# Transformer layer step: FFNs, paged attention, causal convolution, and gated embedding projection

A Trainium2 kernel in Tile, and a series of changes to it. Each change is traced through the code, then its result is given.

The kernel takes 256 prompt rows and 32 sample rows through a gated FFN, a mixing stage with forget-gated attention and a short convolution, a second FFN and a gated embedding projection. `build` collects closures in `steps`; `run_steps` loads weights and cache pages ahead into eight `raw` slots, and each `pair` chunk splits weights into `whi` and `wlo` halves and multiplies them on PE into `mm` banks. Sample attention reads cache pages in `k_round` and `v_round`, which `between` interleaves with projection chunks at numbered marks. Work queued by `defer` is emitted by `run_deferred()` in the middle of a later chunk, or at a forced call between chunks. Semaphores come from tracked reads and writes, and a slot of a tag is reused only after the last access of the tile that held it.

## The inputs

The reference program's inputs, by name, type and shape:

~~~text
x_prompt: float32 [1, 256, 2048]
x_sample: float32 [8, 4, 2048]
p_prompt: float32 [1, 1, 256, 256]
p_sample: float32 [1, 8, 4, 256]
cache_k: float32 [1, 80, 128, 8, 128]
cache_v: float32 [1, 80, 128, 8, 128]
cache_logf: float32 [1, 80, 128, 8]
state_conv: float32 [1, 8, 2, 1024]
page_table: int32 [8, 8]
norm_ffn1: float32 [1, 2048]
w_ffn1_gate: float32 [1, 2048, 5632]
w_ffn1_up: float32 [1, 2048, 5632]
w_ffn1_down: float32 [1, 5632, 2048]
norm_mix: float32 [1, 2048]
w_in: float32 [1, 2048, 6152]
b_f: float32 [1, 8]
conv_w: float32 [1, 3, 1024]
norm_conv_out: float32 [1, 1024]
norm_attn_out: float32 [1, 1024]
w_out: float32 [1, 2048, 2048]
norm_ffn2: float32 [1, 2048]
w_ffn2_gate: float32 [1, 2048, 5632]
w_ffn2_up: float32 [1, 2048, 5632]
w_ffn2_down: float32 [1, 5632, 2048]
norm_ple: float32 [1, 2048]
w_ple_gate: float32 [1, 2048, 2048]
w_ple_proj: float32 [1, 256, 2048]
norm_final: float32 [2048]
~~~

## The kernel

This version passes the check below.

~~~python
from contextlib import ExitStack
import numpy as np
import concourse.bass as bass
import concourse.tile as tile
from concourse import mybir
F32 = mybir.dt.float32
F32R = mybir.dt.float32r
I32 = mybir.dt.int32
AF = mybir.ActivationFunctionType
ALU = mybir.AluOpType
AX = mybir.AxisListType
PSUM = bass.MemoryType.PSUM
DRAM = bass.MemoryType.DRAM
P = 128
D = 2048
KT = D // P
SEQ = 256
DB = 8
DT = 4
NS = DB * DT
NT = SEQ + NS
DFF = 5632
NH = 8
CB = 8
PAGES = 8
PLE = 256
EPS = 1e-6
SCALE = P ** -0.5
NEG = -1e30
UE = 2 + SEQ + DB * 6
RAW = 8
HALVES = 5
CONST_COLS = {}
def constants():
    rows = np.arange(P)
    b, h, t = rows // 32, rows % 32 // 4, rows % 4
    parts = []
    def put(name, a):
        a = np.asarray(a, np.float32)
        full = np.zeros((P, a.shape[1]), np.float32)
        full[: a.shape[0]] = a
        at = sum(x.shape[1] for x in parts)
        CONST_COLS[name] = (a.shape[0], at, at + a.shape[1])
        parts.append(full)
    put("ident", np.eye(P))
    put("ones", np.ones((P, NT)))
    put("meancol", np.full((P, 1), 1.0 / D))
    put("iota", rows[:, None])
    put("headmask", h[:, None] == np.arange(NH)[None])
    put("tri", np.where(np.arange(P)[None] <= rows[:, None], 0.0, NEG))
    cb, ct = np.arange(NS) // DT, np.arange(NS) % DT
    for g in range(2):
        own = (cb[None] == (b + 4 * g)[:, None])
        put(f"newmask{g}", np.where(own & (ct[None] <= t[:, None]), 0.0, NEG))
        put(f"newself{g}", own & (ct[None] == t[:, None]))
    put("tri32", (cb[:, None] == cb[None]) & (ct[:, None] <= ct[None]))
    pb, pg = np.arange(64) // PAGES, np.arange(64) % PAGES
    put("tri64", (pb[:, None] == pb[None]) & (pg[:, None] < pg[None]))
    put("sel64", pb[:, None] == cb[None])
    put("headsel", np.arange(NH)[:, None] == h[None])
    return np.concatenate(parts, 1)
def build(nc, tc, ctx, A, O):
    def pool(name, bufs=1, to=ctx, **k):
        return to.enter_context(tc.tile_pool(name=name, bufs=bufs, reuse_waits="tile", **k))
    v, s, g, pe, sy = nc.vector, nc.scalar, nc.gpsimd, nc.tensor, nc.sync
    cst = pool("cst")
    xp = pool("xp")
    rawp = pool("rawp", RAW)
    wsp = pool("wsp", HALVES)
    drp = pool("drp", space=DRAM)
    ps = pool("ps", 1, space=PSUM)
    def bank(tag, bufs):
        return ps.tile([P, 512], F32, name=tag, tag=tag, bufs=bufs)
    def mmbank():
        return bank("mm", 3)
    spare = {"tags": [("kt", 2), ("va", 2)], "at": 0}
    def ktbank():
        names = [n for n, c in spare["tags"] for _ in range(c)]
        spare["at"] += 1
        n = names[spare["at"] % len(names)]
        return bank(n, dict(spare["tags"])[n])
    cols = A["consts"].shape[1]
    C = cst.tile([P, cols], F32, name="consts")
    h = cst.tile([P, KT, NT], F32, name="h")
    def const(name):
        r, a, b = CONST_COLS[name]
        return C[:r, a:b]
    ident = const("ident")
    gT = cst.tile([P, 120], F32, name="gT")
    G = {}
    def load_gains(names, at, eng):
        rows = sum(A[n].shape[0] for n in names) // P
        t = W["xs" if at == 0 else "f1"][0].tile([rows, P], F32, name=f"gn{at}", bufs=1)
        r = 0
        for name in names:
            n = A[name].shape[0] // P
            d = eng.dma_start(t[r:r + n, :], A[name].rearrange("(k p) -> k p", p=P))
            if eng is sy:
                tc.keep_in_program_order(d)
            G[name] = at + r
            r += n
        return t, at
    def turn_gains(t, at):
        b = ktbank()
        r = t.shape[0]
        pe.transpose(b[:, :r], t, ident[:r, :r])
        v.tensor_copy(gT[:, at:at + r], b[:, :r])
    def gain(name, k):
        a = G[name] + k
        return gT[:, a:a + 1]
    bf = cst.tile([NH, 1], F32, name="bf")
    wf = cst.tile([P, KT, NH], F32, name="wf")
    pidx = cst.tile([64, 1], I32, name="pidx")
    ptb = cst.tile([P, 64], I32, name="ptb")
    idx = cst.tile([P, 64], I32, name="idx")
    def small_loads():
        for to, src in ((bf, A["b_f"].rearrange("(h o) -> h o", o=1)),
                        (wf, A["w_in"][:, 6144:6152].rearrange("(k p) c -> p k c", p=P)),
                        (pidx, A["page_table"].rearrange("b (g o) -> (b g) o", o=1)),
                        (ptb, A["page_table"].rearrange("b g -> (b g)").partition_broadcast(P))):
            tc.keep_in_program_order(sy.dma_start(to, src))
        v.tensor_scalar(idx, ptb, float(P), const("iota"), ALU.mult, ALU.add)
    rs = cst.tile([P, NT], F32, name="rs")
    acc = cst.tile([P, NT], F32, name="acc")
    acc2 = cst.tile([P, NT], F32, name="acc2")
    ones = const("ones")
    diag = cst.tile([P, NT], F32, name="diag")
    n0, n1, n2 = (cst.tile([P, 3], F32, name=f"n{i}") for i in range(3))
    v.memset(n0, 1.0)
    def inv_rms(squares, width):
        m = ktbank()
        for j in range(2):
            pe.matmul(m[:, j:j + 1], squares[:, j * P:j * P + P], const("meancol"), start=True, stop=True)
        pe.matmul(m[:NS, 2:3], squares[:, SEQ:], const("meancol"), start=True, stop=True)
        v.tensor_scalar(n0[:, 0:2], m[:, 0:2], float(D // width), EPS, ALU.mult, ALU.add)
        v.tensor_scalar(n0[:NS, 2:3], m[:NS, 2:3], float(D // width), EPS, ALU.mult, ALU.add)
        s.activation(n1, n0, AF.Sqrt)
        v.reciprocal(n2, n1)
        v.scalar_tensor_tensor(n1, n2, -0.5, n0, ALU.mult, ALU.mult)
        v.tensor_tensor(n1, n1, n2, ALU.mult)
        v.scalar_tensor_tensor(n2, n1, 1.5, n2, ALU.add, ALU.mult)
        return n2
    def norm_scale(out, squares, width):
        r = inv_rms(squares, width)
        b = ktbank()
        for j, n in enumerate((P, P, NS)):
            c = slice(j * P, j * P + n)
            v.tensor_scalar(diag[:n, c], ident[:n, :n], r[:n, j:j + 1], None, ALU.mult)
            pe.matmul(b[:, c], ones[:n, :P], diag[:n, c], start=True, stop=True)
        v.tensor_copy(out, b[:, :NT])
    def split(hi, lo, x, gcol):
        s.activation(hi, x, AF.Copy, scale=gcol)
        v.scalar_tensor_tensor(lo, x, gcol, hi.bitcast(F32), ALU.mult, ALU.subtract)
    X = {}
    def new_x():
        X["hi"] = xp.tile([P, KT, NT], F32R, name="xh", tag="xh")
        X["lo"] = xp.tile([P, KT, NT], F32R, name="xl", tag="xl")
    def make_x(k, gname, work):
        split(X["hi"][:, k, :], X["lo"][:, k, :], h[:, k, :], gain(gname, k))
        squares(k, work)
    def squares(k, work):
        if k == 0:
            s.activation(acc, h[:, k, :], AF.Square)
        else:
            sq = work.tile([P, NT], F32, name="sq", tag="sq", bufs=2)
            s.activation(sq, h[:, k, :], AF.Square)
            (v if k >= KT - 2 else g).tensor_tensor(acc, acc, sq, ALU.add)
    steps = []
    items = []
    state = dict(loaded=0, split=0, used=0, halves_used=0, chunk=0)
    def load_upto(n):
        while state["loaded"] < min(n, len(items)):
            it = items[state["loaded"]]
            if it["kind"] == "w":
                t = rawp.tile([P, it["nk"], 256], F32, name="wraw", tag="raw")
                d = sy.dma_start(t, it["src"].rearrange("(k p) c -> p k c", p=P))
                if state["used"] < 24:
                    tc.keep_in_program_order(d)
            else:
                t = rawp.tile([P, NH * P], F32, name="page", tag="raw")
                g.indirect_dma_start(out=t, out_offset=None, in_=it["src"],
                                     in_offset=bass.IndirectOffsetOnAxis(ap=idx[:, it["j"]:it["j"] + 1], axis=0))
            it["tile"] = t
            state["loaded"] += 1
    halves = []
    def split_upto(n):
        while state["split"] < min(n, len(halves)):
            it, j = halves[state["split"]]
            if "tile" not in it:
                return
            x = it["tile"][:, j:j + 2, :]
            hi = wsp.tile([P, 2, 256], F32R, name="whi", tag="whi")
            lo = wsp.tile([P, 2, 256], F32R, name="wlo", tag="wlo")
            s.activation(hi, x, AF.Copy)
            v.tensor_tensor(lo, x, hi.bitcast(F32), ALU.subtract)
            it["parts"][j] = (hi, lo)
            state["split"] += 1
    def weight(src, k0, nk, c0):
        return dict(kind="w", src=src[k0 * P:(k0 + nk) * P, c0:c0 + 256], nk=nk, parts={})
    def page(src, j):
        return dict(kind="p", src=src, j=j)
    def pair(src, c0, kts, act, evac, k_of=lambda k: k):
        st = {}
        out = []
        chunks = [kts[i:i + 4] for i in range(0, len(kts), 4)]
        for ci, ks in enumerate(chunks):
            it = weight(src, ks[0], len(ks), c0)
            def fn(ci=ci, ks=ks, it=it):
                if ci == 0:
                    st["ps"] = [mmbank(), mmbank()]
                last = ci == len(chunks) - 1
                split_upto(state["halves_used"] + HALVES)
                state["chunk"] += 1
                for b in range(2):
                    if b == 1:
                        run_deferred()
                    o = st["ps"][b][:, :NT]
                    for j, k in enumerate(ks):
                        hi, lo = it["parts"][j // 2 * 2]
                        w = slice(b * P, b * P + P)
                        xh, xl = act(k_of(k))
                        f = ci == 0 and j == 0
                        l = last and j == len(ks) - 1
                        pe.matmul(o, hi[:, j % 2, w], xh, start=f, stop=False)
                        pe.matmul(o, hi[:, j % 2, w], xl, start=False, stop=False)
                        pe.matmul(o, lo[:, j % 2, w], xh, start=False, stop=l)
                    if last:
                        evac(b, o)
                state["halves_used"] += len(ks) // 2
            out.append(([it], fn))
        return out
    def run_steps():
        for its, _ in steps:
            items.extend(its)
            for it in its:
                if it["kind"] == "w":
                    halves.extend((it, j) for j in range(0, it["nk"], 2))
        for its, fn in steps:
            load_upto(state["used"] + RAW)
            fn()
            state["used"] += len(its)
    def do(fn):
        steps.append(([], fn))
    deferred = []
    def defer(fn, chunks=1):
        deferred.append((state["chunk"] + chunks, fn))
    def run_deferred(force=False):
        due = [d for d in deferred if force or d[0] <= state["chunk"]]
        for d in due:
            deferred.remove(d)
        for _, fn in due:
            fn()
    def xact(k):
        return X["hi"][:, k, :], X["lo"][:, k, :]
    def ffn(wg, wu, wd, nextgain, work):
        npairs = DFF // 256
        groups = [range(0, 3), range(3, 6)] + [range(p, p + 4) for p in range(6, npairs, 4)]
        H = {}
        for gi, grp in enumerate(groups):
            def start():
                H["hi"] = work().tile([P, 8, NT], F32R, name="hh", tag="hh", bufs=2)
                H["lo"] = work().tile([P, 8, NT], F32R, name="hl", tag="hl", bufs=2)
            do(start)
            for pi, pr in enumerate(grp):
                sg = {}
                def gate(b, o, sg=sg):
                    w = work()
                    t = w.tile([P, NT], F32, name="tg", tag="tg", bufs=2)
                    v.tensor_tensor(t, o, rs, ALU.mult)
                    u = w.tile([P, NT], F32, name="sg", tag="sg", bufs=2)
                    s.activation(u, t, AF.Silu)
                    r = w.tile([P, NT], F32, name="sr", tag="sr", bufs=3)
                    g.tensor_tensor(r, u, rs, ALU.mult)
                    sg[b] = r
                def up(b, o, sg=sg, pi=pi):
                    t = work().tile([P, NT], F32, name="hd", tag="hd", bufs=2)
                    v.tensor_tensor(t, o, sg[b], ALU.mult)
                    k = 2 * pi + b
                    s.activation(H["hi"][:, k, :], t, AF.Copy)
                    v.tensor_tensor(H["lo"][:, k, :], t, H["hi"][:, k, :].bitcast(F32), ALU.subtract)
                steps.extend(pair(wg, pr * 256, list(range(KT)), xact, gate))
                steps.extend(pair(wu, pr * 256, list(range(KT)), xact, up))
            k0 = grp[0] * 2
            nb = 2 * len(grp)
            lastg = gi == len(groups) - 1
            for ob in range(KT // 2):
                def down(b, o, ob=ob, lastg=lastg):
                    k = 2 * ob + b
                    v.scalar_tensor_tensor(h[:, k, :], o, 0.5, h[:, k, :], ALU.mult, ALU.add)
                    if lastg:
                        if k == 0:
                            new_x()
                        make_x(k, nextgain, work())
                steps.extend(pair(wd, ob * 256, list(range(k0, k0 + nb)),
                                  lambda k: (H["hi"][:, k, :], H["lo"][:, k, :]), down, k_of=lambda k, k0=k0: k - k0))
        do(lambda: defer(lambda: norm_scale(rs, acc, D), 2))
    W = {}
    def opened(name, side="left"):
        st = ExitStack()
        W[name] = (pool(name, to=st, side=side), st)
    def closed(name):
        W.pop(name)[1].close()
    def x_load(c):
        xs = W["xs"][0]
        cs = slice(c * 256, c * 256 + 256)
        xa = xs.tile([P, 2, 256], F32, name="xa", tag="xa", bufs=8)
        xb = xs.tile([NS, 256], F32, name="xb", tag="xb", bufs=8)
        tc.keep_in_program_order(sy.dma_start(xa, A["x_prompt"][:, cs].rearrange("(j p) c -> p j c", p=P)))
        tc.keep_in_program_order(sy.dma_start(xb, A["x_sample"][:, cs]))
        return xa, xb
    def x_turn(k):
        xa, xb = xin[k // 2]
        w = slice(k % 2 * P, k % 2 * P + P)
        t = ktbank()
        pe.transpose(t[:, 0:P], xa[:, 0, w], ident)
        pe.transpose(t[:, P:2 * P], xa[:, 1, w], ident)
        pe.transpose(t[:, 2 * P:NT], xb[:, w], ident[:NS, :NS])
        v.tensor_copy(h[:, k, :], t[:, :NT])
        split(X["hi"][:, k, :], X["lo"][:, k, :], h[:, k, :], gain("norm_ffn1", k))
    def x_squares(c):
        for k in range(4 * c, 4 * c + 4):
            squares(k, W["xs"][0])
    new_x()
    opened("xs", "right")
    do(lambda: opened("f1"))
    ffn(A["w_ffn1_gate"], A["w_ffn1_up"], A["w_ffn1_down"], "norm_mix", lambda: W["f1"][0])
    do(lambda: closed("f1"))
    def first(i, c):
        run = steps[i][1]
        def fn():
            for k in range(4 * c, 4 * c + 4):
                x_turn(k)
            if c < 3:
                run()
                x_squares(c)
            else:
                x_squares(c)
                norm_scale(rs, acc, D)
                run()
                closed("xs")
        steps[i] = (steps[i][0], fn)
    for c in range(4):
        first(2 + c, c)
    def later_loads():
        t = load_gains(["norm_mix", "norm_ffn2", "norm_ple", "norm_final", "norm_conv_out", "norm_attn_out", "conv_w"], 16, sy)
        turn_gains(*t)
        small_loads()
    steps.insert(60, ([], later_loads))
    warm = cst.tile([P, 1], F32, name="warm")
    v.memset(warm, 1.0)
    s.activation(warm, warm, AF.Sqrt)
    a, b = CONST_COLS["ident"][1:]
    s.dma_start(C[:, a:b], A["consts"][:, a:b])
    g1 = load_gains(["norm_ffn1"], 0, s)
    for its, _ in steps[2:6]:
        items.extend(its)
    xin = []
    for c in range(4):
        xin.append(x_load(2 * c))
        xin.append(x_load(2 * c + 1))
        load_upto(c + 1)
    items.clear()
    tc.keep_in_program_order(sy.dma_start(C[:, b:], A["consts"][:, b:]))
    turn_gains(*g1)
    M = {}
    q, k_, za, zc = [None] * NH, [None] * NH, [None] * NH, [None] * CB
    def ttile(i, dt, name):
        return W["tq"][0].tile([P, NT], dt, name=name, tag=f"t{i}")
    FS = drp.tile([DB, NH, PAGES, P], F32, name="FS")
    FP = drp.tile([NH, SEQ], F32, name="FP")
    def fsplit():
        fp = W["fp"][0]
        wfh = fp.tile([P, KT, NH], F32R, name="wfh")
        wfl = fp.tile([P, KT, NH], F32R, name="wfl")
        s.activation(wfh, wf, AF.Copy)
        v.tensor_tensor(wfl, wf, wfh.bitcast(F32), ALU.subtract)
        wh = fp.tile([P, KT, P], F32R, name="wh")
        wl = fp.tile([P, KT, P], F32R, name="wl")
        v.tensor_copy(wh.rearrange("p k (r c) -> p k r c", c=NH), wfh.bitcast(F32).unsqueeze(2).to_broadcast([P, KT, 16, NH]))
        v.tensor_copy(wl.rearrange("p k (r c) -> p k r c", c=NH), wfl.bitcast(F32).unsqueeze(2).to_broadcast([P, KT, 16, NH]))
        M["wf"] = wh, wl
    def fgate():
        fp = W["fp"][0]
        wh, wl = M["wf"]
        fps = mmbank()
        for k in range(KT):
            xh, xl = xact(k)
            pe.matmul(fps[:, :NT], wh[:, k, :], xh, start=k == 0, stop=False)
            pe.matmul(fps[:, :NT], wh[:, k, :], xl, start=False, stop=False)
            pe.matmul(fps[:, :NT], wl[:, k, :], xh, start=False, stop=k == KT - 1)
        def t8(name):
            return fp.tile([NH, NT], F32, name=name)
        z, a, e, u, L, m = (t8(n) for n in ("fz", "fa", "fe", "fu", "fL", "fm"))
        v.tensor_tensor(z, fps[:NH, :NT], rs[:NH, :], ALU.mult)
        v.tensor_scalar(z, z, bf, None, ALU.add)
        v.scalar_tensor_tensor(a, z, -1.0, z, ALU.mult, ALU.max)
        s.activation(e, a, AF.Exp, scale=-1.0)
        v.tensor_scalar(u, e, 1.0, None, ALU.add)
        s.activation(L, u, AF.Ln)
        v.tensor_scalar(m, u, 1.0, None, ALU.subtract)
        v.tensor_tensor(e, e, m, ALU.subtract)
        v.reciprocal(u, u)
        v.tensor_tensor(e, e, u, ALU.mult)
        v.tensor_tensor(L, L, e, ALU.add)
        v.tensor_scalar(z, z, 0.0, None, ALU.min)
        lf = t8("lf")
        v.tensor_tensor(lf, z, L, ALU.subtract)
        FT = fp.tile([NH, SEQ], F32, name="FT")
        v.tensor_tensor_scan(FT, ones[:NH, :SEQ], lf[:, :SEQ], 0.0, ALU.mult, ALU.add)
        g.dma_start(FP, FT)
        defer(lambda: f_natural(lf, FT), 2)
    def f_past():
        fp = W["fp"][0]
        lp = fp.tile([64, P, NH], F32, name="lp")
        g.indirect_dma_start(out=lp.rearrange("p t h -> p (t h)"), out_offset=None, in_=A["cache_logf"],
                             in_offset=bass.IndirectOffsetOnAxis(ap=pidx[:, 0:1], axis=0))
        cum = fp.tile([64, NH, P], F32, name="cum")
        for i in range(NH):
            v.tensor_tensor_scan(cum[:, i, :], ones[:64, :P], lp[:, :, i], 0.0, ALU.mult, ALU.add)
        tot = fp.tile([64, NH], F32, name="tot")
        v.tensor_copy(tot, cum[:, :, P - 1])
        M["tot"] = tot
        def prefix():
            pp = ktbank()
            pe.matmul(pp[:64, :NH], const("tri64"), tot, start=True, stop=True)
            pre = fp.tile([64, NH], F32, name="pre")
            v.tensor_copy(pre, pp[:64, :NH])
            for i in range(NH):
                v.tensor_scalar(cum[:, i, :], cum[:, i, :], pre[:, i:i + 1], None, ALU.add)
            for b in range(DB):
                g.dma_start(FS[b].rearrange("h g t -> g h t"), cum[b * PAGES:(b + 1) * PAGES])
        defer(prefix)
    def f_natural(lf, FT):
        fp = W["fp"][0]
        np_ = ktbank()
        nat = cst.tile([P, 40], F32, name="nat")
        for j in range(2):
            pe.transpose(np_[:, j * NH:j * NH + NH], lf[:, j * P:j * P + P], ident[:NH, :NH])
            pe.transpose(np_[:, 16 + j * NH:16 + j * NH + NH], FT[:, j * P:j * P + P], ident[:NH, :NH])
        pe.transpose(np_[:NS, 32:40], lf[:, SEQ:], ident[:NH, :NH])
        v.tensor_copy(nat[:, :32], np_[:, :32])
        v.tensor_copy(nat[:NS, 32:40], np_[:NS, 32:40])
        g.dma_start(O["logf_prompt"].rearrange("(j p) h -> p j h", p=P), nat[:, :16].rearrange("p (j h) -> p j h", h=NH))
        g.dma_start(O["logf_sample"], nat[:NS, 32:40])
        M["nat"] = nat
        def f_new():
            pn = ktbank()
            pe.matmul(pn[:NS, :NH], const("tri32"), nat[:NS, 32:40], start=True, stop=False)
            pe.matmul(pn[:NS, :NH], const("sel64"), M["tot"], start=False, stop=True)
            Fn = fp.tile([NS, NH], F32, name="Fn")
            v.tensor_copy(Fn, pn[:NS, :NH])
            defer(lambda: f_turn(Fn))
        def f_turn(Fn):
            pt = ktbank()
            pe.transpose(pt[:NH, :NS], Fn, ident[:NS, :NS])
            FnT = fp.tile([NH, NS], F32, name="FnT")
            v.tensor_copy(FnT, pt[:NH, :NS])
            defer(lambda: f_rows(FnT))
        def f_rows(FnT):
            px = ktbank()
            pe.matmul(px[:, :NS], const("headsel"), FnT, start=True, stop=True)
            Fx = fp.tile([P, NS], F32, name="Fx")
            v.tensor_copy(Fx, px[:, :NS])
            M["newbias"], M["Fq"] = [], []
            for gi in range(2):
                nb = cst.tile([P, NS], F32, name=f"nbias{gi}")
                v.tensor_tensor(nb, const(f"newmask{gi}"), Fx, ALU.subtract)
                d = fp.tile([P, NS], F32, name=f"fd{gi}")
                v.tensor_tensor(d, Fx, const(f"newself{gi}"), ALU.mult)
                fq = cst.tile([P, 1], F32, name=f"fq{gi}")
                v.tensor_reduce(fq, d, AX.X, ALU.add)
                M["newbias"].append(nb)
                M["Fq"].append(fq)
        defer(f_new)
    def qk_evac(dst, base, scale, name):
        def fn(i):
            def evac(b, o):
                hh = 2 * i + b
                t = ttile(base + hh, F32, name)
                if scale is None:
                    v.tensor_tensor(t, o, rs, ALU.mult)
                else:
                    v.scalar_tensor_tensor(t, o, scale, rs, ALU.mult, ALU.mult)
                dst[hh] = t
            return evac
        return fn
    def natural(dst_prompt, dst_sample, src):
        t = ktbank()
        pe.transpose(t[:, 0:P], src[:, 0:P], ident)
        pe.transpose(t[:, P:2 * P], src[:, P:2 * P], ident)
        pe.transpose(t[:NS, 2 * P:3 * P], src[:, SEQ:], ident)
        v.tensor_copy(dst_prompt, t[:, :2 * P].rearrange("p (j c) -> p j c", c=P))
        v.tensor_copy(dst_sample, t[:NS, 2 * P:3 * P])
    def k_out(i):
        kp = W["kp"][0]
        kn = kp.tile([P, 2, 256], F32, name="kn", tag="kn", bufs=2)
        ks = kp.tile([NS, 256], F32, name="kns", tag="kns", bufs=2)
        for b in range(2):
            natural(kn[:, :, b * P:b * P + P], ks[:, b * P:b * P + P], k_[2 * i + b])
        c = slice(i * 256, i * 256 + 256)
        g.dma_start(O["k_prompt"][:, c].rearrange("(j p) c -> p j c", p=P), kn)
        g.dma_start(O["k_sample"][:, c], ks)
    def v_evac(i):
        def evac(b, o):
            hh = 2 * i + b
            t = W["kp"][0].tile([P, NT], F32, name="vt", tag="vt", bufs=2)
            v.tensor_tensor(t, o, rs, ALU.mult)
            def out():
                c = slice(hh * P, hh * P + P)
                natural(M["vn"][:, :, c], M["vs"][:, c], t)
                if b == 1:
                    c = slice(i * 256, i * 256 + 256)
                    g.dma_start(O["v_prompt"][:, c].rearrange("(j p) c -> p j c", p=P), M["vn"][:, :, c])
                    g.dma_start(O["v_sample"][:, c], M["vs"][:, c])
            defer(out)
        return evac
    def qpad(gi):
        M.setdefault("qp", {})
        for b in range(4):
            t = W["tq"][0].tile([P, NH, 32], F32, name=f"qp{gi}{b}", tag=f"t{24 + 4 * gi + b}")
            g.memset(t, 0.0)
            M["qp"][gi, b] = t
        for hh in range(NH):
            for b in range(4):
                v.tensor_copy(M["qp"][gi, b][:, hh, 4 * hh:4 * hh + 4],
                              q[hh][:, SEQ + 16 * gi + 4 * b:SEQ + 16 * gi + 4 * b + 4])
    def wide(slot, name):
        return W["mix"][0].tile([P, 9 * P], F32, name=name, tag=f"wide{slot}")
    def fb_load(gi):
        t = wide("ac"[gi], f"Fb{gi}")
        g.dma_start(t[:, :PAGES * P], bass.AP(tensor=FS.tensor, offset=FS.offset + gi * 4 * NH * PAGES * P,
                                              ap=[[PAGES * P, 32], [0, 4], [1, PAGES * P]]))
        M["Fb", gi] = t
        M["s", gi] = wide("ba"[gi], f"s{gi}")[:, :PAGES * P + NS]
    def k_round(gi, r):
        its = [page(A["cache_k"], (4 * gi + b) * PAGES + r) for b in range(4)]
        def fn():
            sc = bank("sc", 1)
            kTs = {}
            def turn(hh):
                t = ktbank()
                for b in range(4):
                    pe.transpose(t[:, b * P:b * P + P], its[b]["tile"][:, hh * P:hh * P + P], ident)
                kT = W["kp"][0].tile([P, 512], F32, name="kT", tag="kT", bufs=3)
                if hh % 2:
                    v.tensor_copy(kT, t)
                else:
                    s.activation(kT, t, AF.Copy)
                kTs[hh] = kT
            def score(hh):
                for b in range(4):
                    pe.matmul(sc[32 * b:32 * b + 32, :P], M["qp"][gi, b][:, hh, :], kTs[hh][:, b * P:b * P + P],
                              start=hh == 0, stop=hh == NH - 1, tile_position=(0, 32 * b))
            for hh in range(NH):
                turn(hh)
                if hh >= 2:
                    score(hh - 2)
            def finish():
                score(NH - 2)
                score(NH - 1)
                c = slice(r * P, r * P + P)
                v.scalar_tensor_tensor(M["s", gi][:, c], sc[:, :P], M["Fq"][gi], M["Fb", gi][:, c], ALU.add, ALU.subtract)
            defer(finish, 0)
        return (its, fn)
    def new_scores(gi):
        sc = bank("sc", 1)
        for hh in range(NH):
            for b in range(4):
                pe.matmul(sc[32 * b:32 * b + 32, :NS], M["qp"][gi, b][:, hh, :], k_[hh][:, SEQ:],
                          start=hh == 0, stop=hh == NH - 1, tile_position=(0, 32 * b))
        v.scalar_tensor_tensor(M["s", gi][:, PAGES * P:], sc[:, :NS], M["Fq"][gi], M["newbias"][gi], ALU.add, ALU.add)
    def softmax(gi):
        mx = W["mix"][0]
        x = M["s", gi]
        nm = mx.tile([P, 1], F32, name=f"nm{gi}")
        sm = mx.tile([P, 1], F32, name=f"sm{gi}")
        v.tensor_reduce(nm, x, AX.X, ALU.max, negate=True)
        s.activation(x, x, AF.Exp, bias=nm, accum_out=sm)
        ri = mx.tile([P, 1], F32, name=f"ri{gi}")
        v.reciprocal(ri, sm)
        M["hm", gi] = mx.tile([P, NH], F32, name=f"hm{gi}")
        v.tensor_scalar(M["hm", gi], const("headmask"), ri, None, ALU.mult)
    def probs_t(gi):
        pt = wide("cb"[gi], f"PT{gi}")
        x = M["s", gi]
        for j in range(2):
            t = ktbank()
            for i in range(4):
                c = (4 * j + i) * P
                pe.transpose(t[:, i * P:i * P + P], x[:, c:c + P], ident)
            v.tensor_copy(pt[:, j * 512:j * 512 + 512], t)
        t = ktbank()
        pe.transpose(t[:NS, :P], x[:, PAGES * P:], ident)
        v.tensor_copy(pt[:NS, 8 * P:], t[:NS, :P])
        M["PT", gi] = pt
    def v_round(gi, r):
        its = [page(A["cache_v"], (4 * gi + b) * PAGES + r) for b in range(4)]
        def fn():
            if r == 0:
                M["va", gi] = [bank("va", 2), bank("va", 2)]
            for e in range(2):
                for b in range(4):
                    pe.matmul(M["va", gi][e][32 * b:32 * b + 32, :], M["PT", gi][:, r * P + 32 * b:r * P + 32 * b + 32],
                              its[b]["tile"][:, e * 512:e * 512 + 512], start=r == 0, stop=False, tile_position=(0, 32 * b))
            if r == PAGES - 1:
                sample_out(gi)
        return (its, fn)
    def sample_out(gi):
        mx = W["mix"][0]
        for e in range(2):
            for b in range(4):
                pe.matmul(M["va", gi][e][32 * b:32 * b + 32, :], M["PT", gi][:NS, 8 * P + 32 * b:8 * P + 32 * b + 32],
                          M["vs"][:, e * 512:e * 512 + 512], start=False, stop=True, tile_position=(0, 32 * b))
        o = mx.tile([P, P], F32, name="so", tag="so", bufs=2)
        for hh in range(NH):
            src = M["va", gi][hh // 4][:, hh % 4 * P:hh % 4 * P + P]
            m = M["hm", gi][:, hh:hh + 1]
            if hh == 0:
                v.tensor_scalar(o, src, m, None, ALU.mult)
            else:
                v.scalar_tensor_tensor(o, src, m, o, ALU.mult, ALU.add)
        defer(lambda: sample_turn(gi, o))
    def sample_turn(gi, o):
        mx = W["mix"][0]
        t = ktbank()
        pe.transpose(t[:, :P], o, ident)
        v.tensor_copy(M["oS"][:, :, 16 * gi:16 * gi + 16].rearrange("p h (b t) -> p h b t", t=DT),
                      t[:, :P].rearrange("p (b h t) -> p h b t", h=NH, t=DT))
        if gi == 1:
            for hh in range(NH):
                split(za[hh][0][:, SEQ:], za[hh][1][:, SEQ:], M["oS"][:, hh, :], gain("norm_attn_out", hh))
            sq = mx.tile([P, NH, NS], F32, name="sqS")
            s.activation(sq, M["oS"], AF.Square)
            v.tensor_reduce(acc[:, SEQ:], sq.rearrange("p h n -> p n h"), AX.X, ALU.add)
    def prompt_head(hh):
        w = W["vp"][0]
        bk = w.tile([P, SEQ], F32, name="bk", tag="bk", bufs=2)
        g.dma_start(bk, FP[hh, :].partition_broadcast(P))
        m = w.tile([P, 2, P], F32, name="pm", tag="pm", bufs=1)
        g.tensor_tensor(m[:, 0, :], const("tri"), bk[:, 0:P], ALU.subtract)
        g.tensor_tensor(m[:, 1, :], const("tri"), bk[:, P:], ALU.subtract)
        sp = ktbank()
        pe.matmul(sp[:, 0:P], q[hh][:, 0:P], k_[hh][:, 0:P], start=True, stop=True)
        pe.matmul(sp[:, P:3 * P], q[hh][:, P:SEQ], k_[hh][:, 0:SEQ], start=True, stop=True)
        x = w.tile([P, 3 * P], F32, name="px", tag="px", bufs=2)
        defer(lambda: prompt_soft(hh, bk, m, sp, x), 0)
        defer(lambda: prompt_turn(hh, x), 2)
    def prompt_soft(hh, bk, m, sp, x):
        w = W["vp"][0]
        f0, f1 = M["nat"][:, 16 + hh:17 + hh], M["nat"][:, 24 + hh:25 + hh]
        v.scalar_tensor_tensor(x[:, 0:P], sp[:, 0:P], f0, m[:, 0, :], ALU.add, ALU.add)
        v.scalar_tensor_tensor(x[:, P:2 * P], sp[:, P:2 * P], f1, bk[:, 0:P], ALU.add, ALU.subtract)
        v.scalar_tensor_tensor(x[:, 2 * P:], sp[:, 2 * P:3 * P], f1, m[:, 1, :], ALU.add, ALU.add)
        st = w.tile([P, 6], F32, name="pst", tag="pst", bufs=2)
        for j, c in enumerate((slice(0, P), slice(P, 3 * P))):
            v.tensor_reduce(st[:, j:j + 1], x[:, c], AX.X, ALU.max, negate=True)
            s.activation(x[:, c], x[:, c], AF.Exp, bias=st[:, j:j + 1], accum_out=st[:, 2 + j:3 + j])
        v.reciprocal(st[:, 4:6], st[:, 2:4])
        for j, c in enumerate((slice(0, P), slice(P, 3 * P))):
            v.tensor_scalar(x[:, c], x[:, c], st[:, 4 + j:5 + j], None, ALU.mult)
    def prompt_turn(hh, x):
        w = W["vp"][0]
        t = ktbank()
        for j in range(3):
            pe.transpose(t[:, j * P:j * P + P], x[:, j * P:j * P + P], ident)
        pT = w.tile([P, 3 * P], F32, name="pT", tag="pT", bufs=1)
        s.activation(pT, t[:, :3 * P], AF.Copy)
        defer(lambda: prompt_values(hh, pT))
    def prompt_values(hh, pT):
        w = W["vp"][0]
        o = ktbank()
        c = slice(hh * P, hh * P + P)
        pe.matmul(o[:, :SEQ], M["vn"][:, 0, c], pT[:, :SEQ], start=True, stop=False)
        pe.matmul(o[:, P:SEQ], M["vn"][:, 1, c], pT[:, SEQ:], start=False, stop=True)
        za[hh] = (ttile(hh, F32R, f"zah{hh}"), ttile(8 + hh, F32R, f"zal{hh}"))
        split(za[hh][0][:, :SEQ], za[hh][1][:, :SEQ], o[:, :SEQ], gain("norm_attn_out", hh))
        if hh == 0:
            s.activation(acc[:, :SEQ], o[:, :SEQ], AF.Square)
        else:
            sq = w.tile([P, NT], F32, name="sq", tag="sq", bufs=2)
            s.activation(sq[:, :SEQ], o[:, :SEQ], AF.Square)
            g.tensor_tensor(acc[:, :SEQ], acc[:, :SEQ], sq[:, :SEQ], ALU.add)
    def state_in():
        t = W["fp"][0].tile([16, CB * P], F32, name="stn")
        g.dma_start(t, A["state_conv"])
        b = ktbank()
        for i in range(CB):
            pe.transpose(b[:, 16 * i:16 * i + 16], t[:, i * P:i * P + P], ident[:16, :16])
        M["st"] = cst.tile([P, CB, DB, 2], F32, name="st")
        v.tensor_copy(M["st"].rearrange("p i b t -> p (i b t)"), b[:, :CB * 16])
    def conv_pair(i):
        u = {}
        def cevac(b, o):
            t = W["vp"][0].tile([P, NT], F32, name="tC", tag="tC", bufs=2)
            v.tensor_tensor(t, o, rs, ALU.mult)
            g.tensor_tensor(t, t, rs, ALU.mult)
            u["c", b] = t
        def hevac(b, o):
            w = W["vp"][0]
            i8 = 2 * i + b
            ue = w.tile([P, UE], F32, name="ue", tag="ue", bufs=2)
            us = ue[:, 2 + SEQ:].rearrange("p (b t) -> p b t", t=6)
            g.memset(ue[:, 0:2], 0.0)
            g.tensor_copy(us[:, :, 0:2], M["st"][:, i8])
            v.tensor_tensor(ue[:, 2:2 + SEQ], o[:, :SEQ], u["c", b][:, :SEQ], ALU.mult)
            v.tensor_tensor(us[:, :, 2:6], o[:, SEQ:].rearrange("p (b t) -> p b t", t=DT),
                            u["c", b][:, SEQ:].rearrange("p (b t) -> p b t", t=DT), ALU.mult)
            y = w.tile([P, UE - 2], F32, name="cy", tag="cy", bufs=2)
            s.activation(y, ue[:, 0:UE - 2], AF.Copy, scale=gain("conv_w", i8))
            v.scalar_tensor_tensor(y, ue[:, 1:UE - 1], gain("conv_w", 8 + i8), y, ALU.mult, ALU.add)
            v.scalar_tensor_tensor(y, ue[:, 2:UE], gain("conv_w", 16 + i8), y, ALU.mult, ALU.add)
            u["y", b] = y
            uc = w.tile([P, 18], F32, name="uc", tag="uc", bufs=3)
            v.tensor_copy(uc[:, 0:2], ue[:, SEQ:SEQ + 2])
            v.tensor_copy(uc[:, 2:18].rearrange("p (b t) -> p b t", t=2), us[:, :, 4:6])
            defer(lambda: conv_out(b, uc), 2)
        def conv_out(b, uc):
            w = W["vp"][0]
            t = ktbank()
            pe.transpose(t[:18, :P], uc, ident)
            if b == 0:
                u["n"] = w.tile([18, 256], F32, name="cn", tag="cn", bufs=1)
            v.tensor_copy(u["n"][:, b * P:b * P + P], t[:18, :P])
            if b == 1:
                c = slice(i * 256, i * 256 + 256)
                g.dma_start(O["conv_prompt"][:, c], u["n"][0:2, :])
                g.dma_start(O["conv_sample"][:, c], u["n"][2:18, :])
        def bevac(b, o):
            w = W["vp"][0]
            i8 = 2 * i + b
            t = w.tile([P, NT], F32, name="tB", tag="tB", bufs=3)
            v.tensor_tensor(t, o, rs, ALU.mult)
            y = u["y", b]
            g.tensor_tensor(t[:, :SEQ], t[:, :SEQ], y[:, :SEQ], ALU.mult)
            ts_ = t[:, SEQ:].rearrange("p (b t) -> p b t", t=DT)
            yv = y[:, SEQ:SEQ + 48].rearrange("p (b t) -> p b t", t=6)
            g.tensor_tensor(ts_, ts_, yv[:, :, 2:6], ALU.mult)
            zc[i8] = (ttile(16 + i8, F32R, f"zch{i8}"), ttile(24 + i8, F32R, f"zcl{i8}"))
            split(zc[i8][0], zc[i8][1], t, gain("norm_conv_out", i8))
            if i8 == 0:
                s.activation(acc2, t, AF.Square)
            else:
                sq = w.tile([P, NT], F32, name="sq", tag="sq", bufs=2)
                s.activation(sq, t, AF.Square)
                g.tensor_tensor(acc2, acc2, sq, ALU.add)
        ks = list(range(KT))
        return (pair(A["w_in"], 1024 + i * 256, ks, xact, cevac) + pair(A["w_in"], 2048 + i * 256, ks, xact, hevac)
                + pair(A["w_in"], i * 256, ks, xact, bevac))
    def mix_start():
        opened("tq")
        opened("fp")
        fsplit()
    def kv_start():
        closed("fp")
        opened("mix")
        mx = W["mix"][0]
        M["vn"] = mx.tile([P, 2, NH * P], F32, name="vn")
        M["vs"] = mx.tile([NS, NH * P], F32, name="vs")
        M["oS"] = mx.tile([P, NH, NS], F32, name="oS")
        opened("kp")
        qpad(0)
        qpad(1)
        fb_load(0)
    def between(fill, marks):
        for i, f in enumerate(fill + [None]):
            for m in marks.get(i, []):
                steps.append(m if isinstance(m, tuple) else ([], m))
            if f is not None:
                steps.append(f)
    ks = list(range(KT))
    win = A["w_in"]
    do(mix_start)
    qe = qk_evac(q, 0, SCALE, "q")
    ke = qk_evac(k_, 8, None, "k")
    for i in range(4):
        steps.extend(pair(win, 3072 + i * 256, ks, xact, qe(i)))
        if i == 0:
            do(fgate)
            do(f_past)
            do(state_in)
    do(lambda: run_deferred(True))
    do(kv_start)
    fill, marks = [], {}
    def at(i, *fns):
        marks.setdefault(i, []).extend(fns)
    for i in range(4):
        fill += pair(win, 4096 + i * 256, ks, xact, ke(i))
    for i in range(4):
        fill += pair(win, 5120 + i * 256, ks, xact, v_evac(i))
    for i in range(CB // 2):
        fill += conv_pair(i)
    for r in range(PAGES):
        at(1 + 3 * r // 2, k_round(0, r))
    for i in range(4):
        at(4 * i + 4, lambda i=i: defer(lambda: k_out(i)))
    at(13, lambda: fb_load(1))
    for r in range(PAGES):
        at(13 + 3 * r // 2, k_round(1, r))
    at(17, lambda: new_scores(0), lambda: new_scores(1), lambda: softmax(0))
    at(26, lambda: softmax(1), lambda: spare.update(tags=[("kt", 2), ("sc", 1)]), lambda: probs_t(0))
    at(30, lambda: probs_t(1))
    for r in range(2 * PAGES):
        at(27 + 7 * r // 2 - r // 8, v_round(r // PAGES, r % PAGES))
    at(33, lambda: closed("kp"), lambda: opened("vp"))
    for hh in range(NH):
        at(35 + 5 * hh, lambda hh=hh: prompt_head(hh))
    between(fill, marks)
    rsa = cst.tile([P, NT], F32, name="rsa")
    do(lambda: run_deferred(True))
    do(lambda: spare.update(tags=[("kt", 2), ("va", 2)]))
    do(lambda: defer(lambda: norm_scale(rs, acc2, CB * P), 1))
    def out_conv(ob):
        def evac(b, o):
            k = 2 * ob + b
            t = W["vp"][0].tile([P, NT], F32, name="tB", tag="tB", bufs=3)
            v.tensor_tensor(t, o, rs, ALU.mult)
            g.tensor_tensor(h[:, k, :], h[:, k, :], t, ALU.add)
        return evac
    def out_attn(ob):
        def evac(b, o):
            k = 2 * ob + b
            w = W["vp"][0]
            t = w.tile([P, NT], F32, name="tB", tag="tB", bufs=3)
            v.tensor_tensor(t, o, rsa, ALU.mult)
            v.tensor_tensor(h[:, k, :], h[:, k, :], t, ALU.add)
            if k == 0:
                new_x()
            make_x(k, "norm_ffn2", w)
        return evac
    for ob in range(KT // 2):
        steps.extend(pair(A["w_out"], ob * 256, list(range(8)), lambda k: zc[k], out_conv(ob)))
        if ob == 0:
            do(lambda: norm_scale(rsa, acc, CB * P))
    for ob in range(KT // 2):
        steps.extend(pair(A["w_out"], ob * 256, list(range(8, 16)), lambda k: za[k - 8], out_attn(ob)))
    def mix_end():
        defer(lambda: norm_scale(rs, acc, D), 2)
        for n in ("vp", "mix", "tq"):
            closed(n)
        opened("f2")
    do(mix_end)
    ffn(A["w_ffn2_gate"], A["w_ffn2_up"], A["w_ffn2_down"], "norm_ple", lambda: W["f2"][0])
    E = {}
    def ple_start():
        closed("f2")
        opened("pl")
        w = W["pl"][0]
        pa = w.tile([P, 2, PLE], F32, name="pa")
        pb = w.tile([NS, PLE], F32, name="pb")
        g.dma_start(pa, A["p_prompt"].rearrange("(j p) c -> p j c", p=P))
        g.dma_start(pb, A["p_sample"])
        E["hi"] = w.tile([P, 2, NT], F32R, name="ph")
        E["lo"] = w.tile([P, 2, NT], F32R, name="plo")
        for k in range(2):
            t = ktbank()
            c = slice(k * P, k * P + P)
            pe.transpose(t[:, 0:P], pa[:, 0, c], ident)
            pe.transpose(t[:, P:2 * P], pa[:, 1, c], ident)
            pe.transpose(t[:, 2 * P:NT], pb[:, c], ident[:NS, :NS])
            s.activation(E["hi"][:, k, :], t[:, :NT], AF.Copy)
            v.tensor_tensor(E["lo"][:, k, :], t[:, :NT], E["hi"][:, k, :].bitcast(F32), ALU.subtract)
        E["yn"] = w.tile([P, 2, D], F32, name="yn")
        E["ys"] = w.tile([NS, D], F32, name="ys")
    def ple_pair(i):
        sg = {}
        def gate(b, o):
            w = W["pl"][0]
            t = w.tile([P, NT], F32, name="tg", tag="tg", bufs=2)
            v.tensor_tensor(t, o, rs, ALU.mult)
            u = w.tile([P, NT], F32, name="sg", tag="sg", bufs=3)
            s.activation(u, t, AF.Sigmoid)
            sg[b] = u
        def proj(b, o):
            k = 2 * i + b
            w = W["pl"][0]
            v.tensor_tensor(sg[b], o, sg[b], ALU.mult)
            v.tensor_tensor(h[:, k, :], h[:, k, :], sg[b], ALU.add)
            y = w.tile([P, NT], F32, name="yt", tag="yt", bufs=3)
            s.activation(y, h[:, k, :], AF.Copy, scale=gain("norm_final", k))
            squares(k, w)
            if k == KT - 1:
                s.activation(warm, warm, AF.Sqrt)
            c = slice(k * P, k * P + P)
            defer(lambda: natural(E["yn"][:, :, c], E["ys"][:, c], y))
        return (pair(A["w_ple_gate"], i * 256, ks, xact, gate)
                + pair(A["w_ple_proj"], i * 256, [0, 1], lambda k: (E["hi"][:, k, :], E["lo"][:, k, :]), proj))
    do(ple_start)
    for i in range(KT // 2):
        steps.extend(ple_pair(i))
    def finish():
        w = W["pl"][0]
        run_deferred(True)
        r = inv_rms(acc, D)
        yp = O["y_prompt"].rearrange("(j p) c -> p j c", p=P)
        for c in (slice(0, D // 2), slice(D // 2, D)):
            v.tensor_scalar(E["yn"][:, 0, c], E["yn"][:, 0, c], r[:, 0:1], None, ALU.mult)
            s.activation(E["yn"][:, 1, c], E["yn"][:, 1, c], AF.Copy, scale=r[:, 1:2])
            sy.dma_start(yp[:, :, c], E["yn"][:, :, c])
        g.tensor_scalar(E["ys"], E["ys"], r[:NS, 2:3], None, ALU.mult)
        sy.dma_start(O["y_sample"], E["ys"])
        closed("pl")
    do(finish)
    run_steps()
_INS = {
    "x_prompt": (SEQ, D), "x_sample": (NS, D), "p_prompt": (SEQ, PLE), "p_sample": (NS, PLE),
    "cache_k": (-1, NH * P), "cache_v": (-1, NH * P), "cache_logf": (-1, P * NH), "state_conv": (DB * 2, CB * P),
    "page_table": (DB, PAGES), "norm_ffn1": (D,), "w_ffn1_gate": (D, DFF), "w_ffn1_up": (D, DFF),
    "w_ffn1_down": (DFF, D), "norm_mix": (D,), "w_in": (D, 6152), "b_f": (NH,), "conv_w": (3 * CB * P,),
    "norm_conv_out": (CB * P,), "norm_attn_out": (NH * P,), "w_out": (D, D), "norm_ffn2": (D,),
    "w_ffn2_gate": (D, DFF), "w_ffn2_up": (D, DFF), "w_ffn2_down": (DFF, D), "norm_ple": (D,),
    "w_ple_gate": (D, D), "w_ple_proj": (PLE, D), "norm_final": (D,),
}
_OUTS = [
    ("y_prompt", (SEQ, D), (1, SEQ, D)), ("y_sample", (NS, D), (DB, DT, D)),
    ("k_prompt", (SEQ, NH * P), (1, 1, SEQ, NH, P)), ("v_prompt", (SEQ, NH * P), (1, 1, SEQ, NH, P)),
    ("logf_prompt", (SEQ, NH), (1, 1, SEQ, NH)), ("conv_prompt", (2, CB * P), (1, 1, 2, CB * P)),
    ("k_sample", (NS, NH * P), (1, DB, DT, NH, P)), ("v_sample", (NS, NH * P), (1, DB, DT, NH, P)),
    ("logf_sample", (NS, NH), (1, DB, DT, NH)), ("conv_sample", (DB * 2, CB * P), (1, DB, 2, CB * P)),
]
def kernel(**inputs):
    import concourse.bacc as _bacc
    import concourse.tile as _tile
    from concourse import mybir as _mybir
    from concourse.bass_utils import run_bass_kernel_spmd as _run
    nc = _bacc.Bacc("TRN2", target_bir_lowering=False, num_devices=1)
    arrays, A, O = {}, {}, {}
    host = {n: np.ascontiguousarray(np.asarray(inputs[n]).reshape(shape)) for n, shape in _INS.items()}
    host["consts"] = constants()
    for name, a in host.items():
        arrays[f"in_{name}_dram"] = a
        A[name] = nc.dram_tensor(f"in_{name}_dram", a.shape, _mybir.dt.from_np(a.dtype), kind="ExternalInput").ap()
    for i, (name, shape, _) in enumerate(_OUTS):
        O[name] = nc.dram_tensor(f"out_{i}_dram", shape, F32, kind="ExternalOutput").ap()
    with _tile.TileContext(nc) as tc, ExitStack() as ctx:
        build(nc, tc, ctx, A, O)
    r = _run(nc, [arrays], core_ids=[0])
    return tuple(r.results[0][f"out_{i}_dram"].reshape(shape) for i, (_, _, shape) in enumerate(_OUTS))
~~~

## The check

Each version is built for the chip and then run in the instruction-level simulator with its race detector on. The run must end, and the outputs must be finite and agree with the reference within bounds. A version can fail by a data race (a PSUM bank conflict among them), a semaphore race, a deadlock, NaN or inf, wrong values, a read of memory that it has not written, or a refusal by the build. The simulator fills memory that was never written with NaN and refuses most reads of bytes that still belong to an earlier tile. Tile gives a tile its slot at its first write; tiles of one tag take their slots in the order in which the code first writes them, while other ready work may be reordered; a deadlock over slots is found when the kernel is built.

## Change 1, to the kernel above

~~~diff
--- before.py
+++ after.py
@@ -429,7 +429,7 @@
                 v.tensor_scalar(cum[:, i, :], cum[:, i, :], pre[:, i:i + 1], None, ALU.add)
             for b in range(DB):
                 g.dma_start(FS[b].rearrange("h g t -> g h t"), cum[b * PAGES:(b + 1) * PAGES])
-        defer(prefix)
+        defer(prefix, 2)
     def f_natural(lf, FT):
         fp = W["fp"][0]
         np_ = ktbank()
@@ -541,7 +541,7 @@
                 t = ktbank()
                 for b in range(4):
                     pe.transpose(t[:, b * P:b * P + P], its[b]["tile"][:, hh * P:hh * P + P], ident)
-                kT = W["kp"][0].tile([P, 512], F32, name="kT", tag="kT", bufs=3)
+                kT = W["kp"][0].tile([P, 512], F32, name="kT", tag="kT", bufs=4)
                 if hh % 2:
                     v.tensor_copy(kT, t)
                 else:
@@ -553,11 +553,11 @@
                               start=hh == 0, stop=hh == NH - 1, tile_position=(0, 32 * b))
             for hh in range(NH):
                 turn(hh)
-                if hh >= 2:
-                    score(hh - 2)
+                if hh >= 3:
+                    score(hh - 3)
             def finish():
-                score(NH - 2)
-                score(NH - 1)
+                for hh in range(NH - 3, NH):
+                    score(hh)
                 c = slice(r * P, r * P + P)
                 v.scalar_tensor_tensor(M["s", gi][:, c], sc[:, :P], M["Fq"][gi], M["Fb", gi][:, c], ALU.add, ALU.subtract)
             defer(finish, 0)
~~~

The change defers `prefix` by two chunks instead of one, gives `kT` four buffers instead of three, and lets `score` trail `turn` by three heads, with `finish` scoring the last three. Two things are to be checked: whether four `kT` slots cover every tile still awaiting `score` when `turn` writes another, and whether `prefix` writes `FS` before `kv_start` closes `fp` and `fb_load(0)` reads it.

`turn(hh)` writes the `kT` of head `hh`, and `score(hh - 3)` follows it once `hh >= 3`. When `turn(hh)` writes, heads `hh - 3` to `hh - 1` are unscored; with the new tile that is four, and `bufs=4` covers them. `finish` scores heads 5, 6 and 7 in the next chunk, and a chunk separates every two rounds. `kp` becomes 16.25 KiB, below the 21.53 KiB of `vp`, which later takes its place. At mark 17 `new_scores(0)` is emitted before that `finish`, but PE work may be reordered and the three scores need nothing from `new_scores`, so the one `sc` slot comes free.

`f_past` runs after the first `q` pair, with twelve chunks of three more pairs ahead. `prefix` falls due in the second of them and emits its eight writes of `FS` there. `closed("fp")` and `fb_load(0)` come after the twelfth. The load reads the part of `FS.tensor` for `b` 0 to 3, so the tracked read-after-write holds it behind the four writes that fill that part. Both places hold.

Verdict: it passes the check.

Result: the version passed the check.

## Change 2, to the kernel above

~~~diff
--- before.py
+++ after.py
@@ -563,7 +563,7 @@
             defer(finish, 0)
         return (its, fn)
     def new_scores(gi):
-        sc = bank("sc", 1)
+        sc = ktbank()
         for hh in range(NH):
             for b in range(4):
                 pe.matmul(sc[32 * b:32 * b + 32, :NS], M["qp"][gi, b][:, hh, :], k_[hh][:, SEQ:],
@@ -644,7 +644,7 @@
         pe.matmul(sp[:, P:3 * P], q[hh][:, P:SEQ], k_[hh][:, 0:SEQ], start=True, stop=True)
         x = w.tile([P, 3 * P], F32, name="px", tag="px", bufs=2)
         defer(lambda: prompt_soft(hh, bk, m, sp, x), 0)
-        defer(lambda: prompt_turn(hh, x), 2)
+        defer(lambda: prompt_turn(hh, x), 3)
     def prompt_soft(hh, bk, m, sp, x):
         w = W["vp"][0]
         f0, f1 = M["nat"][:, 16 + hh:17 + hh], M["nat"][:, 24 + hh:25 + hh]
@@ -731,10 +731,11 @@
             t = w.tile([P, NT], F32, name="tB", tag="tB", bufs=3)
             v.tensor_tensor(t, o, rs, ALU.mult)
             y = u["y", b]
-            g.tensor_tensor(t[:, :SEQ], t[:, :SEQ], y[:, :SEQ], ALU.mult)
+            e = v if i8 >= CB - 2 else g
+            e.tensor_tensor(t[:, :SEQ], t[:, :SEQ], y[:, :SEQ], ALU.mult)
             ts_ = t[:, SEQ:].rearrange("p (b t) -> p b t", t=DT)
             yv = y[:, SEQ:SEQ + 48].rearrange("p (b t) -> p b t", t=6)
-            g.tensor_tensor(ts_, ts_, yv[:, :, 2:6], ALU.mult)
+            e.tensor_tensor(ts_, ts_, yv[:, :, 2:6], ALU.mult)
             zc[i8] = (ttile(16 + i8, F32R, f"zch{i8}"), ttile(24 + i8, F32R, f"zcl{i8}"))
             split(zc[i8][0], zc[i8][1], t, gain("norm_conv_out", i8))
             if i8 == 0:
@@ -742,7 +743,7 @@
             else:
                 sq = w.tile([P, NT], F32, name="sq", tag="sq", bufs=2)
                 s.activation(sq, t, AF.Square)
-                g.tensor_tensor(acc2, acc2, sq, ALU.add)
+                e.tensor_tensor(acc2, acc2, sq, ALU.add)
         ks = list(range(KT))
         return (pair(A["w_in"], 1024 + i * 256, ks, xact, cevac) + pair(A["w_in"], 2048 + i * 256, ks, xact, hevac)
                 + pair(A["w_in"], i * 256, ks, xact, bevac))
@@ -900,7 +901,8 @@
         sy.dma_start(O["y_sample"], E["ys"])
         closed("pl")
     do(finish)
-    run_steps()
+    with tc.manual_schedule(engines={mybir.EngineType.PE}):
+        run_steps()
 _INS = {
     "x_prompt": (SEQ, D), "x_sample": (NS, D), "p_prompt": (SEQ, PLE), "p_sample": (NS, PLE),
     "cache_k": (-1, NH * P), "cache_v": (-1, NH * P), "cache_logf": (-1, P * NH), "state_conv": (DB * 2, CB * P),
~~~

The change gives `new_scores` a `ktbank()` tile, delays `prompt_turn` to three chunks, moves the last `bevac` products to the vector engine, and keeps PE in emitted order. Two things are to be checked: whether every `sc`, `kt` and `va` slot is freed without any later PE instruction, and whether `prompt_turn` reads each `px` tile before its slot is needed again.

The sixteen rounds stand at marks 1, 2, 4, 5, 7, 8, 10, 11, 13, 14, 16, 17, 19, 20, 22 and 23. A weight chunk follows each, and its `run_deferred()` emits `score(6)`, `score(7)` and the read of `sc` before the next round. `new_scores`, emitted right behind `k_round(1, 3)` at mark 17, now draws from `kt` and `va` and takes no `sc` slot. Every `ktbank()` user emits its PE writes together, then a vector or scalar read that PE order does not hold. `ktbank()` gives up `va` at mark 26; `v_round` holds both `va` slots from 27 to `sample_out(0)` at 51, and again from 54 to 78. None of these slots waits for later PE work.

`prompt_head(hh)` stands at mark `35 + 5 * hh`, and `prompt_soft` first writes `px` in that chunk. `prompt_turn`, due at the third chunk, falls in `fill[37 + 5 * hh]`. With two slots, head `hh + 2` needs the tile's slot in `fill[45 + 5 * hh]`, eight chunks later. The last turn is in `fill[72]` of 80 and its `prompt_values` in `fill[73]`, ahead of the `sample_turn` of `gi` 1 in `fill[78]`, so `za` is complete for its readers.

Verdict: it passes the check.

Result: the version passed the check.

## Change 3, on top of change 1

~~~diff
--- before.py
+++ after.py
@@ -408,7 +408,7 @@
         FT = fp.tile([NH, SEQ], F32, name="FT")
         v.tensor_tensor_scan(FT, ones[:NH, :SEQ], lf[:, :SEQ], 0.0, ALU.mult, ALU.add)
         g.dma_start(FP, FT)
-        defer(lambda: f_natural(lf, FT), 2)
+        defer(lambda: f_natural(lf, FT), 4)
     def f_past():
         fp = W["fp"][0]
         lp = fp.tile([64, P, NH], F32, name="lp")
@@ -900,7 +900,8 @@
         sy.dma_start(O["y_sample"], E["ys"])
         closed("pl")
     do(finish)
-    run_steps()
+    with tc.manual_schedule(engines={mybir.EngineType.PE}):
+        run_steps()
 _INS = {
     "x_prompt": (SEQ, D), "x_sample": (NS, D), "p_prompt": (SEQ, PLE), "p_sample": (NS, PLE),
     "cache_k": (-1, NH * P), "cache_v": (-1, NH * P), "cache_logf": (-1, P * NH), "state_conv": (DB * 2, CB * P),
~~~

The change delays `f_natural` from two chunks to four and runs `run_steps()` with PE instructions held in emitted order. Two things are to be checked: whether the chain from `f_natural` through `f_rows` finishes before `kv_start` closes `fp`, and whether `finish` emits its `score` matmuls on one `sc` tile before `k_round` or `new_scores` emits the first matmul on the next.

`fgate` runs after the four chunks of the first `q` pair, and three more pairs, twelve chunks, follow before `kv_start`. `f_natural` falls due in the fourth of these. `f_new`, `f_turn` and `f_rows` each defer by one more, so they are emitted in the fifth, sixth and seventh. `closed("fp")` comes after the twelfth, and the chain is complete by then.

In the version it starts from, a round emits `score(0)` to `score(4)` and leaves `score(5)`, `score(6)`, `score(7)` and the read of `sc` to `finish`. `finish` runs at `run_deferred()` inside the next weight chunk. `at(13 + 3 * r // 2, k_round(1, r))` puts `r` 3 at mark 17, where `new_scores(0)` is appended behind it. `between` emits both before `fill[17]`.

Tag `sc` has one slot. The first matmul of `new_scores(0)` waits for it; the round's tile keeps it until its last three scores have run; those are emitted in `fill[17]`, behind `new_scores(0)`. With PE held to emitted order each waits for the other, and the build stops in a deadlock.

Verdict: it deadlocks.

Result: the version deadlocked.

~~~text
DeadlockException: Deadlock detected!
Tile sc_12960 (needed by I-12961, InstMatmult from kernel.py::569) is waiting for a slot of tag 'sc' (without tag= or offset=, a tile's tag is its name) of pool 'ps' (bufs=1); all of that tag's slots are held by sc_12869.
Tile whi_13085 (needed by I-13087, InstActivation from kernel.py::194) is waiting for a slot of tag 'whi' (without tag= or offset=, a tile's tag is its name) of pool 'wsp' (bufs=5); all of that tag's slots are held by whi_12800, whi_12804, whi_12808, whi_13036, whi_13040.
Tile page_13194 (needed by I-13197, InstDMACopy from kernel.py::181) is waiting for a slot of tag 'raw' of pool 'rawp' (bufs=8); all of that tag's slots are held by page_12794, page_12865, page_12946, page_12950, page_12956, page_13081, page_13113, wraw_12954.
[cut]
~~~

## Change 4, to the kernel above

~~~diff
--- before.py
+++ after.py
@@ -581,7 +581,7 @@
         M["hm", gi] = mx.tile([P, NH], F32, name=f"hm{gi}")
         v.tensor_scalar(M["hm", gi], const("headmask"), ri, None, ALU.mult)
     def probs_t(gi):
-        pt = wide("cb"[gi], f"PT{gi}")
+        pt = W["mix"][0].tile([P, 9 * P], F32, name=f"PT{gi}", tag="fb", bufs=1)
         x = M["s", gi]
         for j in range(2):
             t = ktbank()
@@ -597,6 +597,7 @@
         its = [page(A["cache_v"], (4 * gi + b) * PAGES + r) for b in range(4)]
         def fn():
             if r == 0:
+                probs_t(gi)
                 M["va", gi] = [bank("va", 2), bank("va", 2)]
             for e in range(2):
                 for b in range(4):
~~~

The change moves `PT` from the `wide` slots to a one-buffer tag `fb` in `mix` and adds a `probs_t(gi)` call in `v_round` at `r == 0`, keeping the scheduled calls. Two things are to be checked: whether `mix` with the added `fb` slot fits in SBUF, and whether `PT0`'s last reader, `sample_out(0)`, can finish without any tile queued behind `probs_t(1)`.

`wide` keeps all three of its 4.5 KiB slots, because `Fb0`, `s0` and `Fb1` still take a, b and c. The `[P, 9 * P]` tile of tag `fb` adds 4.5 KiB, so `mix` grows from 28.75 to 33.25 KiB per partition. With `cst` 29.94, `xp` 36, `rawp` 32, `wsp` 20 and `tq` 36 that makes 187.19. The Trainium skill's SBUF page leaves about 208 usable, so about 20.81 remain. `kp` needs 14.25 and fits. At mark 33 `vp` opens in its place; its twelve tags, from three `tB` at 1152 bytes to two `pst` at 32, sum to 22048 bytes, or 21.53 KiB. It does not fit.

`probs_t(1)` at mark 30 fills both `kt` slots and the `sc` slot, and its copies wait for `fb`, which `PT0` holds until `sample_out(0)`. That reads `vs` columns which `natural` writes through later `ktbank()` tiles in `fill[32]`: a second fault, a circle over slots. The first depends on pool sizes alone and stands whatever order the schedule takes, so the build refuses `vp`.

Verdict: the build refuses it.

Result: the version was refused by the build.

~~~text
ValueError: Not enough space for pool "vp" with 21.53125 kb per partition, max_allocated=0 in MemoryType.SB. There was 20.65625 kb per partition left
  Pool allocated at kernel.py:64
  line 935, in kernel: with _tile.TileContext(nc) as tc, ExitStack() as ctx:
~~~
